# A change to a kernel

A Trainium2 kernel in Tile. Each change is traced through the code before it is run; then its result is given, and at the end why.

## The inputs

From the reference program:

~~~python
D_MODEL = 1024
BATCH = 1
SEQ = 256
DEPTH = 2
ATT_HEADS = 8
ATT_QK_DIM = 64
ATT_V_DIM = 2 * ATT_QK_DIM
ATT_QK_WIDTH = ATT_HEADS * 2 * ATT_QK_DIM
ATT_WIDTH = ATT_HEADS * ATT_V_DIM
ROPE_THETA = 10000.0
Q_BLOCK = 128
CONV_WIDTH = 1024
CONV_KERNEL = 31
DN_HEADS = 8
DN_HEAD_DIM = 128
DN_WIDTH = DN_HEADS * DN_HEAD_DIM
DN_SHORT_CONV = 4
DN_CHUNK = 64
N_BRANCHES = 3
RMS_EPS = 1e-6
LN_EPS = 1e-5
IN_WIDTHS = (ATT_QK_WIDTH, ATT_QK_WIDTH, ATT_WIDTH, ATT_WIDTH,
             2 * CONV_WIDTH, CONV_WIDTH,
             DN_WIDTH, DN_WIDTH, DN_WIDTH, DN_WIDTH, DN_HEADS, DN_HEADS,
             N_BRANCHES * D_MODEL)
IN_DIM = sum(IN_WIDTHS)
kernel_name = 'hybrid_diffattn_conformer_gdn_gated_merge'
_first_inputs = setup_inputs
_narrow_inputs = setup_inputs
~~~

The reference program's inputs, by name, type and shape:

~~~text
x: float32 [1, 256, 1024]
positions: int32 [1, 256]
norm_w: float32 [2, 1024]
w_in: float32 [2, 1024, 14352]
lam_qk: float32 [2, 4, 64]
attn_subln_w: float32 [2, 128]
w_attn_out: float32 [2, 1024, 1024]
conv_dw_w: float32 [2, 31, 1024]
conv_dw_b: float32 [2, 1024]
conv_ln_w: float32 [2, 1024]
conv_ln_b: float32 [2, 1024]
w_conv_out: float32 [2, 1024, 1024]
dn_conv_w: float32 [2, 4, 3072]
dn_a_log: float32 [2, 8]
dn_dt_bias: float32 [2, 8]
dn_norm_w: float32 [2, 128]
w_dn_out: float32 [2, 1024, 1024]
w_out: float32 [2, 1024, 1024]
final_norm_w: float32 [1024]
~~~

## The kernel

This version passes the check below. Parts that the changes do not touch are left out, as marked.

~~~python
import math
from contextlib import ExitStack
import numpy as np
import concourse.bass as bass
import concourse.tile as tile
from concourse import mybir
from concourse._compat import with_exitstack
F32 = mybir.dt.float32
F32R = mybir.dt.float32r
BF16 = mybir.dt.bfloat16
I32 = mybir.dt.int32
AF = mybir.ActivationFunctionType
ALU = mybir.AluOpType
AX = mybir.AxisListType
PSUM = bass.MemoryType.PSUM
P = 128
T = 256
D = 1024
KT = D // P
GW = 512
DEPTH = 2
KC = 2
NCH = KT // KC
NEG = -1.0e30
AQ, AK, AV, AZ = 0, 1024, 2048, 3072
CA, CG, CZ = 4096, 5120, 6144
DQ, DK, DV, DZ = 7168, 8192, 9216, 10240
BA = 11264
GATE_A, GATE_C, GATE_D = 11280, 12304, 13328
ORDER = (
    [("in", AV), ("in", AV + GW), ("in", DK), ("in", DK + GW)]
    + [("in", CG), ("in", CA)]
    + [("in", c + h * GW) for h in range(2) for c in (DQ, DV)]
    + [("in", AQ), ("in", AK), ("in", CG + GW), ("in", CA + GW)]
    + [("in", DZ), ("in", DZ + GW), ("in", AQ + GW), ("in", AK + GW)]
    + [p for h in range(2) for p in (("in", GATE_D + h * GW), ("dn", h * GW))]
    + [("in", AZ), ("in", AZ + GW)]
    + [p for h in range(2) for p in (("in", GATE_A + h * GW), ("attn", h * GW))]
    + [("in", CZ), ("in", CZ + GW)]
    + [p for h in range(2) for p in (("in", GATE_C + h * GW), ("conv", h * GW))]
    + [("out", 0), ("out", GW)]
)
NG = len(ORDER)
SIDE = 1.2
HOP = 0.2
DEEP = 1.6
LOOSE = {"V": 0.5, "S": 1.0, "G": 3.0}
FILL = 0.4
AHEAD = 3
RAW = 3
PHASE = {k: (("g", 0), ("y", 0), ("g", 1), ("y", 1)) for k in ("dn", "conv", "attn")}
SEQ = "v0 k0 t0 z0 k1 v1 q0 z1 w0 c0 x0 q1 a0 d1 w1 x1 c1 a1 d2".split()
TAPQ = 8
NV = 1
PC_DB, PC_LW, PC_LB, PC_SC, PC_SUB, PC_DNW, PC_DW = 0, 8, 16, 24, 120, 121, 122
PC_N = 122 + max(1, 2 * NV) * 31
PR_AL, PR_DT, PR_LAM = 0, 8, 16
PR_N = 272
CO_ID, CO_NW, CO_TRI, CO_BDU, CO_OFF, CO_BD, CO_E16, CO_IF = 0, 128, 144, 272, 400, 528, 536, 552
CO_NE = 584
CO_N = 600
PT_N = 4 * P
TWO_PI_PARTS = []
STALLS = None
def _two_pi_parts():
    from fractions import Fraction
    rest = Fraction(31415926535897932384626433832795028841971693993751, 10 ** 49) * 2
    parts = []
    for i in range(6):
        unit = Fraction(1, 2) ** (5 + 8 * i)
        n = int(rest / unit)
        parts.append(float(n * unit))
        rest -= n * unit
    return parts
TWO_PI_PARTS = _two_pi_parts()
@with_exitstack
def kernel_body(
    ctx: ExitStack,
    tc: tile.TileContext,
    x: bass.AP,
    x_t: bass.AP,
# ... lines 82 to 91 left out
):
    nc = tc.nc
    TE = nc.tensor
    ctx.enter_context(tc.manual_schedule(engines={
        mybir.EngineType.PE, mybir.EngineType.DVE, mybir.EngineType.Activation,
        mybir.EngineType.Pool, mybir.EngineType.SP}))
    clk = [0.0]
    busy = {"V": 0.0, "S": 0.0, "G": 0.0}
    live = [None]
    class Engine:
        def __init__(self, eng, key, fixed, per):
            self.eng, self.key, self.fixed, self.per = eng, key, fixed, per
        def __getattr__(self, op):
            def issue(*args, **kw):
                shape = (kw["in_"] if op == "tensor_reduce" else kw.get("out", args[0] if args else None)).shape
                cost = self.fixed + math.prod(shape[1:]) * self.per + (0.2 if "accum_out" in kw else 0.0)
                step = (self.key, lambda: getattr(self.eng, op)(*args, **kw), cost)
                if live[0] is not None:
                    live[0].steps.append(step)
                else:
                    step[1]()
                    busy[self.key] = max(busy[self.key], clk[0]) + cost
            return issue
    V = Engine(nc.vector, "V", 0.16, 1.045e-3)
    S = Engine(nc.scalar, "S", 0.24, 0.83e-3)
    G = Engine(nc.gpsimd, "G", 0.25, 2.4e-3)
    const = ctx.enter_context(tc.tile_pool(name="const", bufs=1))
    lay = ctx.enter_context(tc.tile_pool(name="lay", bufs=1))
    wpool = ctx.enter_context(tc.tile_pool(name="wpool", bufs=1))
    act = ctx.enter_context(tc.tile_pool(name="act", bufs=1))
    wk = ctx.enter_context(tc.tile_pool(name="wk", bufs=2))
    sm = ctx.enter_context(tc.tile_pool(name="sm", bufs=3))
    dram = ctx.enter_context(tc.tile_pool(name="dram", bufs=1, space=bass.MemoryType.DRAM))
    ps_a = ctx.enter_context(tc.tile_pool(name="ps_a", bufs=1, space=PSUM))
    def acc_tile():
        return ps_a.tile([P, GW], F32, name="acc", bufs=4)
    side = [[ps_a.tile([P, GW], F32, name=f"s{i}"), [0.0], 0] for i in range(4)]
    def ring_tile():
        best = min(side, key=lambda s: (any(s[1] is h for h in live[0].held), 1e9 if s[1][0] is None else s[1][0], s[2]))
        prev, best[1] = best[1], [None]
        best[2] += 1
        live[0].steps.append(("slot", prev, 0.0))
        live[0].held.append(best[1])
        return best[0]
    def side_tile():
        return ring_tile()
    def dn_tile():
        return ring_tile()
    def wa():
        return wk.tile([P, 4, P], F32, name="wa", bufs=4)
    def tz4():
        return wk.tile([P, 4, P], F32, name="tz", bufs=4)
    def gt():
        return wk.tile([P, 2, T], F32, name="gt", bufs=2)
    def sq_room():
        return wk.tile([P, P], F32, name="sq", bufs=1)
    def wc():
        return wk.tile([P, 2, T], F32, name="wc", bufs=4)
    def gf():
        return wk.tile([P, 4, P], F32, name="gf", bufs=2)
    def gx():
        return wk.tile([P, 4, P], F32, name="gx", bufs=2)
    def flat(ap):
        return ap.rearrange("p a b -> p (a b)")
    def h4(ap):
        return ap.rearrange("p (h d) -> p h d", h=4)
    def bc_in(ap, n):
        return ap.unsqueeze(2).to_broadcast([ap.shape[0], ap.shape[1], n])
    def bc_mid(ap, n):
        return ap.unsqueeze(1).to_broadcast([ap.shape[0], n, ap.shape[1]])
    x_keep = dram.tile([T, D], F32, name="x_keep")
    v_keep = [dram.tile([P, P], F32, name=f"v_keep{i}") for i in range(2)]
    u_keep = dram.tile([D, T], F32, name="u_keep")
    def big():
        return act.tile([P, 2, D], F32, name="big", bufs=3)
    def load_x(src):
        xt = big()
        for q in range(2):
            for t in range(2):
                qs = slice(q * GW, (q + 1) * GW)
                nc.sync.dma_start(out=xt[:, t, qs], in_=src[t * P:(t + 1) * P, qs])
        return xt
    u4 = const.tile([P, 8, T], F32, name="u4")
    wd = const.tile([P, 2, TAPQ, 4, 32], F32, name="wd")
    cst = const.tile([P, CO_N], F32, name="cst")
    ones = const.tile([P, P], F32, name="ones")
    one = const.tile([P, 1], F32, name="one")
# ... lines 179 to 182 left out
    xt = act.tile([P, KT, T], F32, name="big", bufs=3)
# ... lines 184 to 193 left out
    pos_i = const.tile([P, 2], I32, name="pos_i")
    pat = const.tile([P, PT_N], BF16, name="pat")
# ... lines 196 to 198 left out
    cosk = const.tile([P, 2, 32], F32, name="cosk")
    sink = const.tile([P, 2, 32], F32, name="sink")
    def rsqrt(xa, n, tag, room=None):
        if room is None:
            y = sm.tile([P, n], F32, name="rs_y" + tag, bufs=2)
            t = sm.tile([P, n], F32, name="rs_t" + tag, bufs=2)
# ... lines 205 to 214 left out
    def rope_tables():
        pos_f = sm.tile([P, 2], F32, name="pos_f", bufs=1)
        V.tensor_copy(out=pos_f, in_=pos_i)
        rt = wa()
        ang, kk, ab = [rt[:, i, 0:64].rearrange("p (c d) -> p c d", c=2) for i in range(3)]
        for c in range(2):
            V.tensor_scalar(out=ang[:, c, :], in0=cst[:, CO_IF:CO_IF + 32],
                            scalar1=pos_f[:, c:c + 1], scalar2=None, op0=ALU.mult)
        V.tensor_scalar(out=kk, in0=ang, scalar1=1.0 / (2.0 * math.pi), scalar2=12582912.0,
                        op0=ALU.mult, op1=ALU.add)
        V.tensor_scalar(out=kk, in0=kk, scalar1=-12582912.0, scalar2=None, op0=ALU.add)
        for part in TWO_PI_PARTS:
            V.scalar_tensor_tensor(out=ang, in0=kk, scalar=-part, in1=ang,
                                   op0=ALU.mult, op1=ALU.add)
        lim = 3.1415925
# ... lines 230 to 235 left out
    class Stream:
        def __init__(self, gen, prio):
            self.gen, self.prio, self.steps, self.held, self.marks = gen, prio, [], [], False
            self.t, self.on, self.over, self.done, self.read = clk[0], "", False, False, None
        def trace(self):
            live[0] = self
            try:
                pause = next(self.gen)
                if pause == "read":
                    self.marks = True
                elif pause:
                    self.t, self.on = max(self.t, clk[0]) + pause, ""
            except StopIteration:
                self.over = True
            live[0] = None
        def serve(self, room):
            count, used = 0, 0.0
            while True:
                if not self.steps:
                    for slot in self.held:
# ... lines 256 to 263 left out
                    self.trace()
                    if not self.steps and not self.over:
                        return count, used
                    continue
                key, act_, cost = self.steps[0]
                due = self.t + HOP if self.on != key else 0.0
                if key == "slot":
                    if act_[0] is None or act_[0] + HOP > clk[0]:
                        return count, used
                elif key in ("PE", "SP"):
                    if due > clk[0] or key == "PE" and used >= room:
                        return count, used
                    act_()
                    if key == "PE":
                        clk[0] += cost
                        used += cost
                        self.t = clk[0] + 0.1
                    else:
                        self.t = clk[0] + cost
                    self.on = key
                else:
                    start = max(busy[key], clk[0])
                    if start > clk[0] + DEEP or due > start + LOOSE[key]:
                        return count, used
                    act_()
# ... lines 289 to 292 left out
    def mm(cost, **kw):
        if live[0] is not None:
            live[0].steps.append(("PE", lambda: TE.matmul(**kw), cost))
        else:
            TE.matmul(**kw)
            clk[0] += cost
    def tr(out, in_, n=P):
        live[0].steps.append(
            ("PE", lambda: TE.transpose(out=out, in_=in_, identity=ident[0:n, 0:n]), 0.11))
    def dma(landing, **kw):
        live[0].steps.append(("SP", lambda: nc.sync.dma_start(**kw), landing))
    def add(gen, prio=1):
        s = Stream(gen, prio)
        streams.append(s)
        streams.sort(key=lambda s: s.prio)
        return s
    def pump(room=SIDE):
        lows()
        some, n = False, 1
        while n:
            n = 0
            for s in list(streams):
                c, used = s.serve(room)
                n += c
                room -= used
            some = some or n > 0
        while busy["V"] < clk[0] + FILL and next(taps_left[0], True) is None:
            pass
        return some
    def finish(*ss):
        lost = 0.0
        while not all(s.done and s.t + HOP <= clk[0] for s in ss):
            if not pump(99.0):
                clk[0] += 0.1
                lost += 0.1
                assert lost < 400.0, [(s.gen, s.steps[:1], s.t, clk[0]) for s in streams]
        note([s.gen.__name__ for s in ss], lost)
    def later(prio):
        live[0].prio = prio
        streams.sort(key=lambda s: s.prio)
    def consumed(*ss):
        lost = 0.0
        while not all(s.done or s.read is not None and s.read + HOP <= clk[0] for s in ss):
            if not pump(99.0):
                clk[0] += 0.1
                lost += 0.1
        note("psum", lost)
    def until(*ss):
        while not all(s.done for s in ss):
            yield
        me = live[0]
        me.t, me.on = max([me.t] + [s.t for s in ss]), ""
    def note(what, t):
        if STALLS is not None:
            STALLS.append((what, clk[0], t))
    taps_left = [iter(())]
    heads = {"v": (AV,), "k": (DK,), "c": (CG, CA), "q": (DQ,), "w": (DV,), "a": (AQ, AK), "z": (DZ,)}
    body = [("in", c + int(st[1]) * GW) for st in SEQ for c in heads.get(st[0], ())]
    gates = {"dn": GATE_D, "attn": GATE_A, "conv": GATE_C}
    for mat in ("dn", "attn", "conv"):
        body += [("in", {"attn": AZ, "conv": CZ}[mat] + i * GW) for i in range(2) if mat != "dn"]
        body += [("in", gates[mat] + i * GW) if kind == "g" else (mat, i * GW) for kind, i in PHASE[mat]]
    one_layer = [(ORDER.index(key), c) for key in body for c in range(NCH)]
    one_layer += [(NG - 2 + i, c) for half in range(2) for i in range(2) for c in range(2 * half, 2 * half + 2)]
    queue = [(l, g, c) for l in range(DEPTH) for g, c in one_layer]
    raws, ready = [], []
    taken = [0]
    def load():
        if len(raws) < len(queue):
            raw = wpool.tile([P, KC, GW], F32, name="w_raw", bufs=RAW)
            for kk in range(KC) if not raws else [slice(0, KC)]:
                nc.sync.dma_start(out=raw[:, kk], in_=wts[queue[len(raws)]][:, kk])
            raws.append((raw, clk[0] + 4.5))
    def prepare(cuts=1):
        if len(ready) == len(queue):
            return
        raw, there = raws[len(ready)]
        hi = wpool.tile([P, KC, GW], F32R, name="w_hi", bufs=AHEAD)
        for n in range(cuts):
            kk = slice(n * KC // cuts, (n + 1) * KC // cuts)
            busy["S"] = max(busy["S"], there)
            S.copy(out=hi[:, kk], in_=raw[:, kk])
            halves.append((len(ready), kk, busy["S"] + HOP))
        ready.append([hi, wpool.tile([P, KC, GW], F32R, name="w_lo", bufs=AHEAD), None])
    def lows(upto=-1):
        while halves and (halves[0][2] <= clk[0] + 0.3 or halves[0][0] <= upto):
            n, kk, there = halves.pop(0)
            hi, lo, _ = ready[n]
            busy["V"] = max(busy["V"], there)
            V.tensor_sub(out=lo[:, kk], in0=raws[n][0][:, kk], in1=hi[:, kk].bitcast(F32))
            ready[n][2] = busy["V"] + HOP
            if kk.stop == KC:
                load()
    halves = []
    def take(key):
        assert queue[taken[0]] == key, (queue[taken[0]], key)
        lows(taken[0])
        hi, lo, there = ready[taken[0]]
        taken[0] += 1
        if there > clk[0]:
            note("weights", there - clk[0])
            clk[0] = there
        return hi, lo
    def spent():
        for _ in range(2):
            if len(ready) < taken[0] + AHEAD:
                prepare()
    def step_b(xs, part, ps, k, t):
        (xh, xl), (hi, lo) = xs, part
        kk = k % KC
        ts = slice(t * P, (t + 1) * P)
        mm(0.227, out=ps[t], lhsT=xh[:, k, ts], rhs=hi[:, kk, :], start=(k == 0), stop=False)
        mm(0.227, out=ps[t], lhsT=xh[:, k, ts], rhs=lo[:, kk, :], start=False, stop=False)
        mm(0.227, out=ps[t], lhsT=xl[:, k, ts], rhs=hi[:, kk, :], start=False, stop=(k == KT - 1))
    def dense(l, key, step, ps, evac, need):
        consumed(*guards[-2:-1])
        for k in range(KT):
            for s in need:
                if k == 4 * s[0]:
                    finish(s[1])
            if k % KC == 0:
                part = take((l, ORDER.index(key), k // KC))
            step(part, k)
            if k == KT - 1:
                guards.append(add(evac(ps), 0))
            if k % KC == KC - 1:
                spent()
            pump()
        return guards[-1]
    guards = []
    def group_b(l, key, xs, evac, need=()):
        ps = [acc_tile() for _ in range(2)]
        def step(part, k):
            for t in range(2):
                step_b(xs, part, ps, k, t)
                if not t:
                    pump()
        return dense(l, key, step, ps, evac, need)
    def group_out(l, xs, evacs, need, split):
        consumed(*guards[-2:])
        ps = [[acc_tile() for _ in range(2)] for _ in range(2)]
        for half in range(2):
            finish(need[half])
            for i in range(2):
                ks = range(half * KT // 2, (half + 1) * KT // 2)
                parts = {}
                if split and half and i:
                    for t in range(2):
                        for k in ks:
                            if k // KC not in parts:
                                parts[k // KC] = take((l, NG - 2 + i, k // KC))
                            step_b(xs, parts[k // KC], ps[i], k, t)
                        evacs[i](ps[i], t)
                    continue
                for k in ks:
                    if k % KC == 0:
                        parts[k // KC] = take((l, NG - 2 + i, k // KC))
                    for t in range(2):
                        step_b(xs, parts[k // KC], ps[i], k, t)
                    if k == KT - 1:
                        evacs[i](ps[i])
                    if k % KC == KC - 1:
                        spent()
                    pump()
    def group_a(l, key, xs, evac, need=()):
        xh, xl = xs
        ps = [acc_tile().rearrange("p (f t) -> p f t", f=2) for _ in range(2)]
        def step(part, k):
            hi, lo = part
            kk = k % KC
            for f in range(4):
                o = ps[f // 2][:, f % 2, :]
                fs = slice(f * P, (f + 1) * P)
                last = k == KT - 1 and f % 2 == 1
                mm(0.12, out=o, lhsT=hi[:, kk, fs], rhs=xh[:, k, :], start=(k == 0 and f % 2 == 0), stop=False)
                mm(0.12, out=o, lhsT=hi[:, kk, fs], rhs=xl[:, k, :], start=False, stop=False)
                mm(0.12, out=o, lhsT=lo[:, kk, fs], rhs=xh[:, k, :], start=False, stop=last)
                if f == 1:
                    pump()
        return dense(l, key, step, ps, evac, need)
    def transpose4(src, tile_):
        tp = h4(tile_)
        for j in range(4):
            tr(tp[:, j, :], src(j))
        return tp
    def split_t(src, dh, dl, k0, t, scale=None, tile_=None):
        tp = transpose4(src, side_tile() if tile_ is None else tile_)
        oh = dh[:, k0:k0 + 4, t * P:(t + 1) * P]
        ol = dl[:, k0:k0 + 4, t * P:(t + 1) * P]
        if scale is None:
            S.copy(out=oh, in_=tp)
            V.tensor_sub(out=ol, in0=tp, in1=oh.bitcast(F32))
        else:
            S.activation(out=oh, in_=tp, func=AF.Copy, scale=scale)
            V.scalar_tensor_tensor(out=ol, in0=tp, scalar=scale, in1=oh.bitcast(F32),
                                   op0=ALU.mult, op1=ALU.subtract)
    def start_norm():
        return {
            "h": (act.tile([P, KT, T], F32R, name="h_hi"), act.tile([P, KT, T], F32R, name="h_lo")),
            "ss": sm.tile([P, 2, 2], F32, name="nss", bufs=2),
        }
    def square_half(xt, ss, q, t):
        S.activation(out=flat(wc()), in_=xt[:, t, q * GW:(q + 1) * GW], func=AF.Square,
                     accum_out=ss[:, t, q:q + 1])
    def inv_rms(ss):
        n = ss.shape[1]
        ms = sm.tile([P, n], F32, name="nms", bufs=2)
        V.tensor_reduce(out=ms, in_=ss, axis=AX.X, op=ALU.add)
        V.tensor_scalar(out=ms, in0=ms, scalar1=1.0 / D, scalar2=1e-6, op0=ALU.mult, op1=ALU.add)
        return rsqrt(ms, n, "n")
# ... lines 503 to 524 left out
    def first_part(k):
        sc = nwt[:, k:k + 1]
        xh, xl = st_n["h"]
        S.activation(out=xh[:, k, :], in_=xt[:, k, :], func=AF.Copy, scale=sc)
        V.scalar_tensor_tensor(out=xl[:, k, :], in0=xt[:, k, :], scalar=sc, in1=xh[:, k, :].bitcast(F32),
                               op0=ALU.mult, op1=ALU.subtract)
    def first_half():
        yield 1.5
        for k in range(4, KT):
            first_part(k)
            yield
    def first_squares():
        yield from until(s_f)
        sums = wc()[:, 0, :]
        for q in range(2):
            sq = wa().rearrange("p (a b) d -> p a (b d)", a=2)
            sq2 = wa().rearrange("p (a b) d -> p a (b d)", a=2)
            for n, s in enumerate((sq, sq2)):
                S.activation(out=s, in_=xt[:, 4 * q + 2 * n:4 * q + 2 * n + 2, :], func=AF.Square)
# ... lines 544 to 555 left out
        ms = sm.tile([P, 2], F32, name="nms", bufs=2)
# ... lines 557 to 568 left out
    for _ in range(8):
        TE.matmul(out=idle[:, 0:P], lhsT=ones, rhs=ones, start=True, stop=True)
    clk[0] = 5.0
    st_n = start_norm()
    for k in range(2):
# ... lines 574 to 578 left out
    prepare()
    clk[0] = 6.5
    s_f = add(first_half())
    s_r = [(1, s_f)]
    s_q = add(first_squares(), 0.1)
    for l in range(DEPTH):
        lambda_init = 0.8 - 0.6 * math.exp(-0.3 * l)
        pc = lay.tile([P, PC_N], F32, name="pc")
        nc.sync.dma_start(out=pc, in_=pch[l])
        pr = lay.tile([P, 16], F32, name="pr")
        nc.sync.dma_start(out=pr, in_=prow[l:l + 1, 0:16].to_broadcast([P, 16]))
        wb = wc()
        wb = flat(wb)[:, 0:KT * 16].rearrange("p (k n) -> p k n", n=16)
        nc.sync.dma_start(out=wb, in_=wba[l])
        H = hh, hl = st_n["h"]
        wbs = lay.tile([P, KT, 32], F32R, name="wbs")
        scw = pc[:, PC_SC:PC_SC + 96]
        dww = pc[:, PC_DW:PC_N]
        ln2 = lay.tile([P, 16], F32, name="ln2")
        ln4 = lay.tile([P, 16], F32, name="ln4")
        nwc = lay.tile([P, 2], F32, name="nwc")
        nlam = lay.tile([P, 1], F32, name="nlam")
        beta = lay.tile([P, 2, 8], F32, name="beta")
        gg = lay.tile([P, 3, 2, 16], F32, name="gg")
        ng = lay.tile([P, 16], F32, name="ng")
        eg = lay.tile([P, 16], F32, name="eg")
        neg_eg = lay.tile([P, 8], F32, name="neg_eg")
        dec = lay.tile([P, 8], F32, name="dec")
        rnh = lay.tile([P, 2], F32, name="rnh")
        rnb = lay.tile([P, T], F32, name="rnb")
        cosr = lay.tile([P, 2, 64], F32, name="cosr")
        sinr = lay.tile([P, 2, 64], F32, name="sinr")
        lamr = wc()
        lamr = flat(lamr)[:, 0:256]
        nc.sync.dma_start(out=lamr, in_=prow[l:l + 1, PR_LAM:PR_LAM + 256].to_broadcast([P, 256]))
        def params():
# ... lines 615 to 624 left out
            lamp = sm.tile([P, 2, 64], F32, name="dn_t1", bufs=1)
            lamv = lamr.rearrange("p (a b d) -> p a b d", a=2, b=2)
            V.tensor_tensor(out=lamp, in0=lamv[:, :, 0, :], in1=lamv[:, :, 1, :], op=ALU.mult)
            lams = sm.tile([P, 2], F32, name="lams", bufs=1)
            V.tensor_reduce(out=lams, in_=lamp, axis=AX.X, op=ALU.add)
            lame = sm.tile([P, 2], F32, name="lame", bufs=1)
# ... lines 631 to 633 left out
        def params_stream():
            yield 5.0
            params()
        def norm_stream():
# ... lines 638 to 640 left out
            else:
                yield from until(s_r[1][1])
                st_n["rn"] = rn = inv_rms(st_n["ss"])
            dgt = wa()
            for t in range(2):
                V.tensor_scalar(out=dgt[:, t, :], in0=ident, scalar1=rn[:, t:t + 1], scalar2=None,
                                op0=ALU.mult)
            yield
            pr_ = side_tile()
            mm(0.431, out=pr_[:, 0:T], lhsT=ones, rhs=flat(dgt)[:, 0:T], start=True, stop=True)
            S.copy(out=rnb, in_=pr_[:, 0:T])
            V.tensor_scalar(out=rnh, in0=rn, scalar1=0.5, scalar2=None, op0=ALU.mult)
        def rope_scale():
            for t in range(2):
                for half in range(2):
                    r = st_n["rn"][:, t:t + 1]
                    cols = slice(half * 32, half * 32 + 32)
                    V.tensor_scalar(out=cosr[:, t, cols], in0=cosk[:, t, :], scalar1=r, scalar2=None,
                                    op0=ALU.mult)
                    V.tensor_scalar(out=sinr[:, t, cols], in0=sink[:, t, :], scalar1=r,
                                    scalar2=2.0 * half - 1.0, op0=ALU.mult, op1=ALU.mult)
        def ba_stream():
# ... lines 663 to 678 left out
            za, zn, ze, zu, zl, zc, zr = [sm.tile([P, 2, 8], F32, name=f"sp{i}", bufs=1) for i in range(7)]
# ... lines 680 to 687 left out
            ea = sm.tile([P, 8], F32, name="ea", bufs=1)
# ... lines 689 to 711 left out
            rem = sm.tile([P, P], F32, name="dn_t1", bufs=1)[0:96]
            mid = sm.tile([96, P], BF16, name="crm", bufs=1)
# ... lines 714 to 719 left out
        vab = [vab[:, i] for i in range(2)]
        def evac_v(i):
            def f(ps):
                yield from until(s_norm)
                for t in range(2):
                    S.activation(out=vab[i][:, t, :], in_=ps[t], func=AF.Copy, scale=st_n["rn"][:, t:t + 1])
            return f
        if l:
            finish(s_r[0][1])
        s_norm = add(norm_stream(), 0.1)
        s_par = add(params_stream())
        s_ba = add(ba_stream(), 0.2)
        first = [s_r]
        s_v, s_zd, s_za, s_cz, stored, s_cv = [], [], [], [], [], {}
        gating, merging = {}, {}
        def raw_need():
            return first.pop() if first else []
        def v_group(i):
            s_v.append(group_b(l, ("in", AV + i * GW), H, evac_v(i), need=raw_need()))
        def evac_dn(hs, w, dst):
            tbase = (8, 0, 16)[w] + 4 * hs
            def rest(ps):
                yield from until(s_norm, s_par)
                css = [wc() for _ in range(2)]
                for cs, p_ in zip(css, ps):
                    V.tensor_tensor(out=cs, in0=p_, in1=bc_mid(rnb, 2), op=ALU.mult)
                yield "read"
                later((0.25 + 0.2 * hs, 1.8, 1.8)[w])
                for f, cs in enumerate(css):
                    cv = dst[:, 2 * f:2 * f + 2, :]
                    wts_ = [scw[:, (tbase + 2 * f + i) * 4:(tbase + 2 * f + i + 1) * 4] for i in range(2)]
                    for i in range(2):
                        S.activation(out=cv[:, i, :], in_=cs[:, i, :], func=AF.Copy, scale=wts_[i][:, 3:4])
                    yield
                    for s in range(1, 4):
                        for i in range(2):
                            V.scalar_tensor_tensor(out=cv[:, i, s:T], in0=cs[:, i, 0:T - s],
                                                   scalar=wts_[i][:, 3 - s:4 - s], in1=cv[:, i, s:T],
                                                   op0=ALU.mult, op1=ALU.add)
                        if s < 3:
                            yield
                    S.activation(out=cs, in_=cv, func=AF.Tanh)
                    yield
                    V.scalar_tensor_tensor(out=cv, in0=cs, scalar=1.0, in1=cv, op0=ALU.add, op1=ALU.mult)
            return rest
        def apply4(mat, rhs):
            pm = h4(dn_tile())
            for h in range(4):
                mm(0.218, out=pm[:, h, :], lhsT=mat(h), rhs=rhs(h), start=(h == 0), stop=(h == 3))
            return pm
        crow = lay.tile([96, P], BF16, name="crow")
        def dn_keys(hs, st):
            yield from until(s_ba, *s_e[hs, 0], *s_k[:hs])
            k = st["kq"][:, :, 0, :]
            st["vo"] = []
            vc = sm.tile([P, 2, 4, 16], F32, name="dn_vc", bufs=2)
            for c in range(2):
# ... lines 777 to 788 left out
                pm = apply4(lambda h: k[:, h, c * P:(c + 1) * P], lambda h: k[:, h, c * P:(c + 1) * P])
                kk = gf()
                V.tensor_tensor(out=kk, in0=pm, in1=e, op=ALU.mult)
                vd = gf()
                G.tensor_tensor(out=vd, in0=kk, in1=bc_mid(bdu, 4), op=ALU.mult)
                V.tensor_reduce(out=vc[:, c], in_=vd.rearrange("p h (b i) -> p h i b", b=8),
                                axis=AX.X, op=ALU.add)
                vo = wk.tile([P, 4, P], F32, name=f"dn_vo{c}", bufs=2)
                G.tensor_tensor(out=vo, in0=kk, in1=bc_mid(offm, 4), op=ALU.mult)
                st["vo"].append(vo)
                yield
            vcf = vc.rearrange("p c h i -> p (c h) i")
            ssd = sm.tile([P, 8, 16], F32, name="dn_t1", bufs=1)
            V.tensor_tensor(out=ssd, in0=vcf, in1=bc_mid(eye16, 8), op=ALU.mult)
            sse = sm.tile([P, 8], F32, name="sse", bufs=2)
            V.tensor_reduce(out=sse, in_=ssd, axis=AX.X, op=ALU.add)
            V.tensor_scalar(out=sse, in0=sse, scalar1=1e-6, scalar2=None, op0=ALU.add)
            gam = sm.tile([P, 2, 4], F32, name="gam", bufs=2)
            V.reciprocal(out=gam.rearrange("p c h -> p (c h)"), in_=sse)
            V.tensor_tensor(out=gam, in0=gam, in1=beta[:, :, 4 * hs:4 * hs + 4], op=ALU.mult)
            ngam = sm.tile([P, 2, 4], F32, name="ngam", bufs=2)
# ... lines 810 to 813 left out
            nrep = act.tile([P, 16, 8, 16], F32, name=("y_hi", "t8")[hs], bufs=(1, 2)[hs])
            rs = rsqrt(sse, 8, "k")
            nk = sm.tile([P, 8], F32, name="nk", bufs=2)
# ... lines 817 to 826 left out
            z = sm.tile([P, 8, 16], F32, name="dn_z", bufs=1)
            V.tensor_copy(out=z, in_=bc_mid(eye16, 8))
            for i in range(1, 16):
                t1 = sm.tile([P, 8, 16], F32, name="dn_t1", bufs=1)
                V.tensor_tensor(out=t1[:, :, 0:i + 1], in0=z[:, :, 0:i + 1],
                                in1=nrep[:, 0:i + 1, :, i].rearrange("p j c -> p c j"), op=ALU.mult)
                V.tensor_reduce(out=z[:, :, i:i + 1], in_=t1[:, :, 0:i + 1], axis=AX.X, op=ALU.add)
                if i % 3 == 0 or i == 7:
                    yield 6.0 if i == 7 else None
            if hs == 0:
                yield "read"
            st["di"], st["mv"], st["m2"] = [], [], []
            dm = act.tile([P, 2, 2, 4, P], F32, name="t8", bufs=2)
# ... lines 840 to 846 left out
            for c in range(2):
# ... lines 848 to 862 left out
                mq = wk.tile([P, 4, P], F32, name=f"dn_vo{c}", bufs=2)
# ... lines 864 to 868 left out
        def dn_queries(hs, st):
            yield from until(*s_e[hs, 1])
            while "nk" not in st:
                yield
            kq = st["kq"]
# ... lines 874 to 888 left out
            sse = sm.tile([P, 8], F32, name="sseq", bufs=2)
            V.tensor_scalar(out=sse, in0=pss[:, 0:8], scalar1=1e-6, scalar2=None, op0=ALU.add)
            rs = rsqrt(sse, 8, "q")
            fq = sm.tile([P, 8], F32, name="fq", bufs=2)
# ... lines 893 to 900 left out
        def dn_values(hs, st):
            yield from until(*s_e[hs, 2], *s_x[:hs])
            while "nk" not in st:
                yield
            vv, nk = st["vv"], st["nk"]
            st["rr"] = []
            for c in range(2):
                tp = transpose4(lambda h: vv[:, h, c * P:(c + 1) * P], dn_tile())
                r = wk.tile([P, 4, P], F32, name=f"dn_r{c}", bufs=1)
                V.tensor_tensor(out=r, in0=tp, in1=bc_in(nk[:, 4 * c:4 * c + 4], P), op=ALU.mult)
                st["rr"].append(r)
                yield
        def dn_x(hs, st, prev):
# ... lines 914 to 916 left out
            so = sm.tile([P, 2, 4], F32, name="so", bufs=2)
            for c in range(2):
# ... lines 919 to 940 left out
                if c == 0:
# ... lines 942 to 946 left out
                    s1 = wk.tile([P, 4, P], F32, name="dn_s1", bufs=1)
# ... lines 948 to 973 left out
        pt_all = act.tile([P, 2, 2, 4, P], F32, name="y_lo")
        sts = [{}, {}]
        od = [act.tile([P, 2, D], F32, name="o_d")]
        s_k, s_x = [], []
        s_e = {(hs, w): [] for hs in range(2) for w in range(3)}
        def k_group(hs):
            sts[hs]["kq"] = big().rearrange("p a (h t) -> p (a h) t", h=4).rearrange(
                "p (w h) t -> p h w t", w=2)
            s_e[hs, 0].append(group_a(l, ("in", DK + hs * GW), H, evac_dn(hs, 0, sts[hs]["kq"][:, :, 0, :]),
                    need=raw_need()))
            s_k.append(add(dn_keys(hs, sts[hs]), 0.3 + 0.1 * hs))
        us = []
        def c_groups(s):
            tgs = []
            def evac_g(ps):
                yield from until(s_norm)
                tgs.extend(gt() for _ in range(2))
                for f, tg in enumerate(tgs):
                    V.tensor_tensor(out=tg, in0=ps[f], in1=bc_mid(rnb, 2), op=ALU.mult)
                for tg in tgs:
                    S.activation(out=tg, in_=tg, func=AF.Tanh, scale=0.5)
                for tg in tgs:
                    V.scalar_tensor_tensor(out=tg, in0=tg, scalar=1.0, in1=bc_mid(rnb, 2),
                                           op0=ALU.add, op1=ALU.mult)
            def evac_u(ps):
                yield from until(s_g)
                u = wk.tile([P, 4, T], F32, name="c_u", bufs=2)
# ... lines 1001 to 1005 left out
                stored.append(s)
                if s == 0 and NV:
                    taps_left[0] = conv_steps()
                if s == 0 and NV < 2:
                    s_cv[NV] = add(conv_load(NV))
            s_g = group_a(l, ("in", CG + s * GW), H, evac_g)
            group_a(l, ("in", CA + s * GW), H, evac_u)
        ac = act.tile([P, 8, T], F32, name="c_acc")
        def conv_steps():
            for ct in range(0, 2 * NV, 2):
                for i in range(2):
                    S.activation(out=ac[:, ct + i, :], in_=us[0][:, ct + i, :], func=AF.Identity,
# ... lines 1018 to 1020 left out
                for sh in range(1, 31):
                    for i in range(2):
                        w0 = (ct + i) * 31 + 30 - sh
                        V.scalar_tensor_tensor(out=ac[:, ct + i, sh:T], in0=us[0][:, ct + i, 0:T - sh],
                                               scalar=dww[:, w0:w0 + 1], in1=ac[:, ct + i, sh:T],
                                               op0=ALU.mult, op1=ALU.add)
                        yield
        def conv_load(n):
            dma(0.1, out=wd.rearrange("p f q j c -> p (f q j c)"), in_=cwd[l, n - NV])
            while len(stored) <= n // 2:
                yield
            yield 3.0
            for i in range(4):
                dma(0.1 if i < 3 else 6.0, out=u4[32 * i:32 * i + 32, :, i:T],
                    in_=u_keep[n * 2 * P:(n + 1) * 2 * P, 0:T - i].rearrange("(g c) t -> c g t", c=32))
        s_co = []
        def conv_out(ps, f, ct):
            S.activation(out=ac[:, ct, :], in_=ps[:, f, :], func=AF.Identity, scale=0.5,
                         bias=pc[:, PC_DB + ct:PC_DB + ct + 1])
            yield
        def conv_group(n):
            while n not in s_cv:
                finish(guards[-1])
            finish(s_cv[n])
# ... lines 1045 to 1057 left out
        def q_group(hs):
            s_e[hs, 1].append(group_a(l, ("in", DQ + hs * GW), H, evac_dn(hs, 1, sts[hs]["kq"][:, :, 1, :])))
            sts[hs]["sq"] = add(dn_queries(hs, sts[hs]))
        def dv_group(hs):
            if hs:
                finish(sts[0]["sv"])
            sts[hs]["vv"] = wk.tile([P, 4, T], F32, name="vv", bufs=1)
            s_e[hs, 2].append(group_a(l, ("in", DV + hs * GW), H, evac_dn(hs, 2, sts[hs]["vv"])))
            sts[hs]["sv"] = add(dn_values(hs, sts[hs]))
        def x_start(hs):
            s_x.append(add(dn_x(hs, sts[hs], (s_k[hs], sts[hs]["sq"], sts[hs]["sv"])), 0.5))
        ats = [{"r0": None}, {"r0": None}]
        def evac_rope(ras):
            def f(ps):
                yield from until(s_tab[0])
                for t in range(2):
                    pv = ps[t].rearrange("p (g d) -> p g d", d=64)
                    ra = wa().rearrange("p h (w d) -> p (h w) d", w=2)
                    V.tensor_tensor(out=ra, in0=pv, in1=bc_mid(cosr[:, t, :], 8), op=ALU.mult)
                    rb = wa().rearrange("p h (w d) -> p (h w) d", w=2)
                    for half in range(2):
                        a, b = half * 32, (1 - half) * 32
                        V.tensor_tensor(out=rb[:, :, a:a + 32], in0=pv[:, :, b:b + 32],
                                              in1=bc_mid(sinr[:, t, a:a + 32], 8), op=ALU.mult)
                    G.tensor_tensor(out=ra, in0=ra, in1=rb, op=ALU.add)
                    ras.append(ra)
                    yield
            return f
        def rope_stream(ras, dT, scale, s_ev):
            yield from until(s_ev)
            for t in range(2):
                rf = flat(ras[t])
                tp = transpose4(lambda h: rf[:, h * P:(h + 1) * P], side_tile())
                S.activation(out=dT[:, :, t * P:(t + 1) * P], in_=tp, func=AF.Copy, scale=scale)
                yield
        def attention(hs, qT, kT, prev):
            yield from until(*prev, *s_a[:hs], *s_v)
            va = vab[hs]
            r0 = sm.tile([P, 2, 4], F32, name="a_r0", bufs=2)
            so = sm.tile([P, 2, 4], F32, name="so2", bufs=2)
            def scores(blk, pr_):
# ... lines 1099 to 1110 left out
                for m in range(2):
                    nmx = sm.tile([P, 2], F32, name=f"nmx{m}", bufs=2)
                    V.tensor_reduce(out=nmx, in_=scs[m], axis=AX.X, op=ALU.max, negate=True)
                    nmxs.append(nmx)
                for ii in range(2):
                    h = 2 * pr_ + ii
                    pe = wk.tile([P, 2, T], F32, name="a_pe", bufs=2)[:, :, 0:e]
                    sums = sm.tile([P, 2], F32, name="a_sum", bufs=3)
# ... lines 1119 to 1121 left out
                    rec = sm.tile([P, 2], F32, name="a_rec", bufs=3)
                    V.reciprocal(out=rec, in_=sums)
                    V.tensor_copy(out=r0[:, blk, h:h + 1], in_=rec[:, 0:1])
                    rr1 = sm.tile([P, 1], F32, name="a_rr", bufs=3)
# ... lines 1126 to 1131 left out
            def weigh(blk, pr_, pes):
                e = (blk + 1) * P
                ats_ = []
                for ii in range(2):
                    tp = dn_tile()
                    for kb in range(blk + 1):
                        tr(tp[:, kb * P:(kb + 1) * P], pes[ii][:, 0, kb * P:(kb + 1) * P])
                    at = wk.tile([P, T], F32, name="a_at", bufs=2)[:, 0:e]
                    S.copy(out=at, in_=tp[:, 0:e])
                    ats_.append(at)
                return ats_
            def combine(blk, pr_, ats_):
                po = dn_tile()[:, 0:2 * P].rearrange("p (h d) -> p h d", h=2)
                for ii in range(2):
                    h = 2 * pr_ + ii
                    for kb in range(blk + 1):
                        mm(0.218, out=po[:, ii, :], lhsT=ats_[ii][:, kb * P:(kb + 1) * P],
                           rhs=va[:, kb, h * P:(h + 1) * P],
                           start=(ii == 0 and kb == 0), stop=(ii == 1 and kb == blk))
                return po
            units = [(blk, p) for blk in (1, 0) for p in range(2)]
# ... lines 1153 to 1178 left out
        def qk_groups(hs):
            if hs == 0:
                consumed(s_k[0])
                qk = act.tile([P, 2, 4, T], F32, name="y_hi")
            else:
                qk = act.tile([P, 2, 4, T], F32, name="t8", bufs=2)
# ... lines 1185 to 1191 left out
        def evac_z(out_list):
            def f(ps):
                yield from until(s_norm)
                out_list.extend(tz4() for _ in range(2))
                for t, tz in enumerate(out_list):
                    S.activation(out=flat(tz), in_=ps[t], func=AF.Tanh, scale=rnh[:, t:t + 1])
                for t, tz in enumerate(out_list):
                    V.scalar_tensor_tensor(out=flat(tz), in0=flat(tz), scalar=1.0, in1=ps[t],
                                           op0=ALU.add, op1=ALU.mult)
            return f
        def z_stream(i, t, o, tzs, ro, col, y, prev):
            yield from until(*prev)
            if not y:
                y.extend(act.tile([P, KT, T], F32R, name=n) for n in ("y_hi", "y_lo"))
            rv = sm.tile([P, 4], F32, name="zrv", bufs=4)
# ... lines 1207 to 1214 left out
        zds = [[], []]
        def dz_group(i):
            s_zd.append(group_b(l, ("in", DZ + i * GW), H, evac_z(zds[i])))
        s_tab = []
        def tables_stream():
            if l == 0:
                rope_tables()
            yield from until(s_norm)
            rope_scale()
        def tables(_):
            s_tab.append(add(tables_stream()))
        steps = {"v": v_group, "k": k_group, "c": c_groups, "q": q_group, "w": dv_group, "x": x_start,
                 "a": qk_groups, "z": dz_group, "t": tables, "d": conv_group}
        for step in SEQ:
            if step == "a1":
                finish(s_x[0])
            steps[step[0]](int(step[1]))
        yd = []
        s_z = [(i, add(z_stream(i, t, lambda t, i: od[0][:, t, i * GW:(i + 1) * GW], zds[i],
                            lambda i=i: sts[i]["ro"], 1, yd, (s_x[i], s_x[1], s_zd[i], s_a[0])), 0.55))
               for i in range(2) for t in range(2)]
        def y_phase(gate, mat, y, after=None):
            gts = [[], []]
            def evac_gate(i):
                def f(ps):
                    yield from until(s_norm)
                    for t in range(2):
                        g = flat(gt())
                        S.activation(out=g, in_=ps[t], func=AF.Tanh, scale=rnh[:, t:t + 1])
                        gts[i].append(g)
                return f
            def evac_y(i):
                def f(ps):
                    yield from until(gating[mat, i], *merging.get(i, ()))
                    outs = [merged[:, t, i * GW:(i + 1) * GW] for t in range(2)]
                    for t in range(2):
                        V.scalar_tensor_tensor(out=outs[t] if mat == "dn" else gts[i][t], in0=gts[i][t],
                                               scalar=1.0, in1=ps[t], op0=ALU.add, op1=ALU.mult)
                    if mat != "dn":
                        for t in range(2):
                            G.tensor_tensor(out=outs[t], in0=outs[t], in1=gts[i][t], op=ALU.add)
                return f
            for kind, i in PHASE[mat]:
                if kind == "g":
                    gating[mat, i] = group_b(l, ("in", gate + i * GW), H, evac_gate(i))
                else:
                    merging[i] = (group_b(l, (mat, i * GW), y[0], evac_y(i), need=y[1]),)
                if after is not None:
                    after(kind, i)
        pieces = [ac[:, 2 * n:2 * n + 2, :] for n in range(4)]
        tcs = []
        s_ln = []
        yc = []
        def ln_stream():
            while len(s_co) < 8 - 2 * NV:
                yield
            yield from until(*s_co)
# ... lines 1272 to 1281 left out
            mm(0.431, out=pmu[:, 0:T], lhsT=ones, rhs=rsum[:, 0, :], start=True, stop=True)
            mu = flat(gx())[:, 0:T]
            S.copy(out=mu, in_=pmu[:, 0:T])
            yield
# ... lines 1286 to 1298 left out
            yield
            var = flat(gx())[:, 0:T]
            V.tensor_scalar(out=var, in0=pvar[:, 0:T], scalar1=1.0 / D, scalar2=1e-5, op0=ALU.mult, op1=ALU.add)
            room = flat(gx())
            rv = rsqrt(var, T, None, (room[:, 0:T], room[:, T:2 * T]))
            for n, pz in enumerate(pieces):
# ... lines 1305 to 1314 left out
        def ln_out(n):
            while len(s_cz) <= n // 2:
                yield
            yield from until(s_ln[0], s_cz[n // 2], *s_a)
            if not yc:
                yc.extend([act.tile([P, KT, T], F32R, name="t8", bufs=2) for _ in range(2)])
            uc = pieces[n]
            G.tensor_tensor(out=uc, in0=uc, in1=tcs[n], op=ALU.mult)
            oh = yc[0][:, 2 * n:2 * n + 2, :]
            S.copy(out=oh, in_=uc)
            V.tensor_sub(out=yc[1][:, 2 * n:2 * n + 2, :], in0=uc, in1=oh.bitcast(F32))
            yield
# ... lines 1327 to 1329 left out
        def last_conv(kind, i):
            if kind == "g" and not i:
                conv_group(3)
        y_phase(GATE_D, "dn", (yd, s_z), last_conv)
        def evac_cz(ps):
            yield from until(s_norm)
            tzs = [tz4().rearrange("p (a h) d -> p a (h d)", a=2) for _ in range(2)]
            ths = [wc() for _ in range(2)]
            for f in range(2):
                V.tensor_tensor(out=tzs[f], in0=ps[f], in1=bc_mid(rnb, 2), op=ALU.mult)
            for f in range(2):
                S.activation(out=ths[f], in_=tzs[f], func=AF.Tanh, scale=0.5)
            for f in range(2):
                V.scalar_tensor_tensor(out=tzs[f], in0=ths[f], scalar=1.0, in1=tzs[f],
                                       op0=ALU.add, op1=ALU.mult)
            tcs.extend(tzs)
# ... lines 1346 to 1355 left out
        def merged_stream(i, mhl):
            yield from until(*merging[i])
            for t in range(2):
                split_t(lambda j: merged[:, t, i * GW + j * P:i * GW + (j + 1) * P], *mhl, 4 * i, t, 0.5,
                        tile_=side_tile() if t == 0 else dn_tile())
                yield
        mhl = []
        s_m = []
        def after_conv(kind, i):
            if kind == "y":
                if not i:
                    mhl.extend([act.tile([P, KT, T], F32R, name=n) for n in ("o_d", "c_acc")])
                s_m.append(add(merged_stream(i, mhl)))
        y_phase(GATE_A, "attn", (ya, s_z))
        for s in range(2):
            s_cz.append(group_a(l, ("in", CZ + s * GW), H, evac_cz))
        y_phase(GATE_C, "conv", (yc, [(n / 2, s) for n, s in enumerate(s_lo)]), after_conv)
        if not last:
            st_o = start_norm()
            ss_o = st_o["ss"]
        else:
            ss_o = [sm.tile([P, 1, 2], F32, name="nso", bufs=2) for _ in range(2)]
            nw = wk.tile([P, D], F32, name="vv", bufs=1)
            nc.sync.dma_start(out=nw, in_=fnw.to_broadcast([P, D]))
            res = [wk.tile([P, D], F32, name="c_u", bufs=2) for _ in range(2)]
        def evac_out(i):
            hs_ = slice(i * GW, (i + 1) * GW)
            def f(ps, *only):
                for t in only or range(2):
                    xs = xt[:, t, hs_]
                    V.tensor_tensor(out=xs, in0=ps[t], in1=xs, op=ALU.add)
                    if not last:
                        nc.sync.dma_start(out=x_keep[t * P:(t + 1) * P, hs_], in_=xs)
                        if t:
                            s_r.append((i, add(raw_half(xt, l + 1, st_o, i))))
                        continue
                    S.activation(out=flat(wc()), in_=xs, func=AF.Square, accum_out=ss_o[t][:, 0, i:i + 1])
                    if i == 0:
                        V.tensor_tensor(out=res[t][:, hs_], in0=xs, in1=nw[:, hs_], op=ALU.mult)
                        continue
                    rn = inv_rms(ss_o[t])
                    V.tensor_tensor(out=res[t][:, hs_], in0=xs, in1=nw[:, hs_], op=ALU.mult)
                    for q in range(2):
                        part = res[t][:, q * GW:(q + 1) * GW]
                        if q == 0:
                            S.activation(out=part, in_=part, func=AF.Copy, scale=rn)
                        else:
                            V.tensor_scalar(out=part, in0=part, scalar1=rn, scalar2=None, op0=ALU.mult)
                        (nc.sync, nc.scalar)[q].dma_start(
                            out=out[t * P:(t + 1) * P, q * GW:(q + 1) * GW], in_=part)
# ... lines 1406 to 1416 left out
    same = (p[:, None] // 16) == (p[None, :] // 16)
# ... lines 1418 to 1425 left out
def _patterns():
    import ml_dtypes
    f = np.float32
    p = np.arange(P)
    c = np.zeros((P, PT_N), f)
    c[:, 0:16] = (p[:, None] % 32) == np.arange(16)[None, :]
    c[:, P:2 * P] = np.eye(P, dtype=f)
    c[:, 2 * P:3 * P] = np.where(p[:, None] <= p[None, :], f(0), f(NEG))
    c[:, 3 * P:4 * P] = np.where(p[:, None] < p[None, :], f(NEG), f(0))
    return c.astype(ml_dtypes.bfloat16)
def kernel(**inputs):
    import concourse.bacc as _bacc
    from concourse.bass_utils import run_bass_kernel_spmd as _run
    a = {k: np.asarray(v) for k, v in inputs.items()}
    mats = {"in": a["w_in"], "dn": a["w_dn_out"], "attn": a["w_attn_out"],
            "conv": a["w_conv_out"], "out": a["w_out"]}
    wts = np.empty((DEPTH, NG, NCH, P, KC, GW), np.float32)
    for l in range(DEPTH):
        for g, (m, c) in enumerate(ORDER):
            blk = mats[m][l][:, c:c + GW]
            wts[l, g] = blk.reshape(NCH, KC, P, GW).transpose(0, 2, 1, 3)
    wba = np.ascontiguousarray(
        a["w_in"][:, :, BA:BA + 16].reshape(DEPTH, KT, P, 16).transpose(0, 2, 1, 3))
    def chan(v, n):
        return v.reshape(DEPTH, -1, n, P).transpose(0, 3, 2, 1).reshape(DEPTH, P, -1)
    pch = np.concatenate(
        [chan(a["conv_dw_b"], 8), chan(a["conv_ln_w"], 8),
         chan(a["conv_ln_b"], 8), chan(a["dn_conv_w"], 24),
         chan(a["attn_subln_w"], 1), chan(a["dn_norm_w"], 1),
         chan(a["conv_dw_w"][:, :, :max(1, 2 * NV) * P], max(1, 2 * NV))], axis=2)
    taps = np.zeros((DEPTH, 4 * TAPQ, D), np.float32)
    taps[:, :31] = a["conv_dw_w"][:, ::-1]
    taps = taps[:, :, 2 * NV * P:].reshape(DEPTH, TAPQ, 4, 4 - NV, 2, 4, 32)
    cwd = np.zeros((DEPTH, 4 - NV, 4, 32, 2, TAPQ, 4, 32), np.float32)
    for c in range(32):
        cwd[:, :, :, c, :, :, :, c] = taps[..., c].transpose(0, 3, 2, 4, 1, 5)
    cwd = cwd.reshape(DEPTH, 4 - NV, P, 2 * TAPQ * 4 * 32)
    prow = np.concatenate(
        [a["dn_a_log"], a["dn_dt_bias"],
# ... lines 1465 to 1475 left out
    for name, v in arrays.items():
        v = np.ascontiguousarray(v)
        feed[f"in_{name}"] = v
        aps.append(nc.dram_tensor(f"in_{name}", v.shape, mybir.dt.from_np(v.dtype), kind="ExternalInput").ap())
    aps.append(nc.dram_tensor("out_0", (T, D), F32, kind="ExternalOutput").ap())
# ... lines 1481 to 1485 left out
~~~

## The check

Each version is built for the chip and then run in the instruction-level simulator with its race detector on. The run must end, and the outputs must be finite and agree with the reference within bounds. A version can fail by a data race, a semaphore race, a deadlock, NaN or inf, wrong values, a read of memory that it has not written, or a refusal by the build. The simulator fills memory that was never written with NaN and refuses most reads of bytes that still belong to an earlier tile. Tile gives a tile its slot at its first write; tiles of one tag take their slots in the order in which the code first writes them, while other ready work may be reordered; a deadlock over slots is found when the kernel is built.

## Change 1, to the kernel above

~~~diff
--- before.py
+++ after.py
@@ -48,10 +48,11 @@
 FILL = 0.4
 AHEAD = 3
 RAW = 3
-PHASE = {k: (("g", 0), ("y", 0), ("g", 1), ("y", 1)) for k in ("dn", "conv", "attn")}
-SEQ = "v0 k0 t0 z0 k1 v1 q0 z1 w0 c0 x0 q1 a0 d1 w1 x1 c1 a1 d2".split()
+PHASE = {k: (("g", 0), ("y", 0), ("g", 1), ("y", 1)) for k in ("conv", "attn")}
+PHASE["dn"] = (("g", 0), ("g", 1), ("y", 0), ("y", 1))
+SEQ = "v0 k0 t0 z0 k1 v1 q0 w0 c0 x0 q1 d0 w1 x1 d1 a0 c1 z1 a1 d2".split()
 TAPQ = 8
-NV = 1
+NV = 0
 PC_DB, PC_LW, PC_LB, PC_SC, PC_SUB, PC_DNW, PC_DW = 0, 8, 16, 24, 120, 121, 122
 PC_N = 122 + max(1, 2 * NV) * 31
 PR_AL, PR_DT, PR_LAM = 0, 8, 16
@@ -142,7 +143,7 @@
     def tz4():
         return wk.tile([P, 4, P], F32, name="tz", bufs=4)
     def gt():
-        return wk.tile([P, 2, T], F32, name="gt", bufs=2)
+        return wk.tile([P, 2, T], F32, name="gt", bufs=4)
     def sq_room():
         return wk.tile([P, P], F32, name="sq", bufs=1)
     def wc():
@@ -373,10 +374,12 @@
             busy["S"] = max(busy["S"], there)
             S.copy(out=hi[:, kk], in_=raw[:, kk])
             halves.append((len(ready), kk, busy["S"] + HOP))
-        ready.append([hi, wpool.tile([P, KC, GW], F32R, name="w_lo", bufs=AHEAD), None])
+        ready.append([hi, None, None])
     def lows(upto=-1):
-        while halves and (halves[0][2] <= clk[0] + 0.3 or halves[0][0] <= upto):
+        while halves and halves[0][0] < taken[0] + 2 and (halves[0][2] <= clk[0] + 0.3 or halves[0][0] <= upto):
             n, kk, there = halves.pop(0)
+            if kk.start == 0:
+                ready[n][1] = wpool.tile([P, KC, GW], F32R, name="w_lo", bufs=2)
             hi, lo, _ = ready[n]
             busy["V"] = max(busy["V"], there)
             V.tensor_sub(out=lo[:, kk], in0=raws[n][0][:, kk], in1=hi[:, kk].bitcast(F32))
@@ -744,7 +747,7 @@
                 for cs, p_ in zip(css, ps):
                     V.tensor_tensor(out=cs, in0=p_, in1=bc_mid(rnb, 2), op=ALU.mult)
                 yield "read"
-                later((0.25 + 0.2 * hs, 1.8, 1.8)[w])
+                later((0.25 + 0.2 * hs, 0.7, 0.7)[w])
                 for f, cs in enumerate(css):
                     cv = dst[:, 2 * f:2 * f + 2, :]
                     wts_ = [scw[:, (tbase + 2 * f + i) * 4:(tbase + 2 * f + i + 1) * 4] for i in range(2)]
~~~

### Trace

1. The diff, in order.
 - `PHASE["dn"]` becomes g0, g1, y0, y1. It touches the order of `body`, the `gt` tiles and the `acc` banks.
 - `SEQ` moves z1, a0 and d1 later and adds d0.
 - `NV` goes 1 to 0. It touches `PC_N`, `cwd`, `taps_left`, `s_cv` and the `s_co` count.
 - `gt` bufs go 2 to 4.
 - `w_lo` is made in `lows`, with bufs 2 in place of 3, under a new guard `halves[0][0] < taken[0] + 2`.
 - `later` priorities for w=1 and w=2 go from 1.8 to 0.7.

2. Weight order. `body` and the step loop both iterate `SEQ` and `PHASE`. With dn, `body` gives GATE_D 0, GATE_D 512, dn 0, dn 512, and `y_phase` walks the same tuple. The `assert queue[taken[0]] == key` therefore sees matching keys. z1 yields DZ+512 and a0 yields AQ, AK in both. This closes.

3. Shapes for NV=0. `PC_N` = 122 + 31 = 153. On the host, `chan(conv_dw_w[:, :, :128], 1)` gives 31 columns and the rest gives 8+8+8+96+1+1 = 122, so 153 agrees. `taps` reshapes 1024 into 4·2·4·32 = 1024. `cwd` has 4 entries, indexed `n - NV` = 0..3. All in range.

4. Who starts the convolution? In `evac_u`, `stored.append(0)` runs, `NV` is false so `taps_left[0]` stays `iter(())`, and `NV < 2` adds `s_cv[0]`. In `pump`, `next(taps_left[0], True)` returns True, which is not None, so the loop ends. `conv_load(0)` finds `len(stored)` 1 > 0. d0 comes after c0 and its `while n not in s_cv` finishes the last guard, the `evac_u` stream if still needed. `conv_load(2)` waits for two stored entries. c1 precedes d2, so that wait is met.

5. Is every part of `ac` written? The groups are d0, d1, d2 and `conv_group(3)` from `last_conv`, which fires on g with i=0 once. Four groups of two channel tiles match the count `8 - 2 * NV` = 8 in `ln_stream`. The body of `conv_group` is partly left out; on its printed part the four calls replace the three calls and the tap loop. Channel tiles 0 and 1 now come from PE through `conv_out`. `us[0]` is no longer read by taps, which only frees `c_u` earlier.

6. Space. `gt` adds 2·2048 = 4096 bytes per partition. `w_lo` is 2·512·4 = 4096 bytes and loses one slot. `pc` shrinks by 31·4 = 124 bytes. Growth is nil or negative.

7. `gt` order. dn g0 takes two, dn g1 takes two, and four slots hold them until y0 and y1 read them. The dn branch of `evac_y` writes `merged`, whose first writer stays dn. The attn gates come after two AZ groups, and `consumed(*guards[-2:-1])` has by then passed the dn y1 evacuation. Accumulators: each group takes two of four banks, and the guard before last must be consumed, so g0, g1 and y0 rotate. y0 waits on `gating["dn", 0]`, already issued. No cycle appears here.

8. Does `take` ever return None for lo? `lows(taken[0])` forces all halves with index up to `taken[0]`, and that index is below `taken[0] + 2`. The tile is made when `kk.start == 0`, which is the first cut for cuts 1 or 2. Later cuts find it in `ready[n][1]`. Lo is always written before its matmul.

9. Does `prepare` run past `raws`? `spent` reaches index taken+2, whose raw is loaded after sub taken-1, already forced by `take`. `w_hi` index taken+2 takes the slot of taken-1 after that part is through. Closed.

10. Does `w_lo` with two slots hold? `take` of index j sets taken = j+1, so the guard admits j+2, which needs the slot of j. In `group_b` the part has matmuls k0 t0, k0 t1, k1 t0, k1 t1 at 0.68 each, with pumps between. `spent` issued the copy of hi j+2 at the part's start; its half is due near 1.09+0.2 = 1.29, admitted from about clk 0.99. The sub can thus be issued at the pump at 1.36 while k1 still has to read lo j. DVE then waits for PE matmuls issued later.

11. Is that a cycle? The k1 matmuls need only hi j, lo j and H, all older. A cycle needs a PE step Y put before the last k1 matmul, waiting on a vector step X put behind the sub. `serve` issues Y only when `self.t + HOP` has passed. The sub is modelled at 1.23, X at 0.2 to 0.7, plus 0.2: Y is due 1.6 to 2.1 after the sub, at about 3.0 or later, while the last pump before k1 t1 is at 2.04. Without side work the cycle is shut out.

12. With side work, `room` allows about 1.2 per pump. Side matmuls of 1.0 or more between sub and last pump could let Y in. `serve` and `dn_x` are partly left out, so the printed lines neither show nor exclude such a spot. Scalar and vector backlog push the sub and X later, which helps.

13. `group_out`. Under `split` two parts stay held over both t passes, but nothing is pumped there. The evacuation puts only vector, scalar and DMA work behind a sub, and the t=1 matmuls wait on none of it. `finish` inside `dense` runs at even k, between parts, when lo j has all its readers issued. Both close.

14. `later` 0.7 against 0.5 for `dn_x` changes only the service order. `s_k[:hs]` and `finish(sts[0]["sv"])` still order the single `vv` and the `t8` tiles. Data edges are tracked by Tile, so no race arises from the order.

15. Weighing. No missing writer, shape error or space growth is found. The riskiest access is the first write of `w_lo` j+2 while lo j is still read; the line that mostly closes it is `due = self.t + HOP if self.on != key else 0.0` with its compare against `clk[0]`. A slot deadlock at build is the remaining possibility. The forecast leans to a pass, with limited confidence.

Verdict before the run: it passes the check (chance of passing: 60 in 100).

### Result

The version deadlocked.

~~~text
DeadlockException: Deadlock detected!
Tile w_raw_2502 (needed by I-2503, InstDMACopy from kernel.py::365) is waiting for a slot of tag 'w_raw' (without tag= or offset=, a tile's tag is its name) of pool 'wpool' (bufs=3); all of that tag's slots are held by w_raw_2334, w_raw_2380, w_raw_2417.
Tile w_lo_2500 (needed by I-2501, InstTensorTensor from kernel.py::109) is waiting for a slot of tag 'w_lo' (without tag= or offset=, a tile's tag is its name) of pool 'wpool' (bufs=2); all of that tag's slots are held by w_lo_2378, w_lo_2415.
Tile w_hi_2544 (needed by I-2545, InstTensorCopy from kernel.py::109) is waiting for a slot of tag 'w_hi' (without tag= or offset=, a tile's tag is its name) of pool 'wpool' (bufs=3); all of that tag's slots are held by w_hi_2349, w_hi_2395, w_hi_2479.
If the tiles on a line above must be live at the same time, raise bufs= for their tag or give some of them another tag.
  line 1484, in kernel: with tile.TileContext(nc) as tc:
~~~

## Trying a fix

Step 10 found the premature write: the sub I-2501 (kernel.py::109) wants a third `w_lo` while w_lo_2378 and w_lo_2415 hold both. `taken[0] + 2` admits part j+2 during part j; step 12's side work likely closes the wait. A repair can hold that sub until part j's matmuls are issued.

~~~diff
--- before.py
+++ after.py
@@ -377,5 +377,5 @@
         ready.append([hi, None, None])
     def lows(upto=-1):
-        while halves and halves[0][0] < taken[0] + 2 and (halves[0][2] <= clk[0] + 0.3 or halves[0][0] <= upto):
+        while halves and halves[0][0] < taken[0] + 1 and (halves[0][2] <= clk[0] + 0.3 or halves[0][0] <= upto):
             n, kk, there = halves.pop(0)
             if kk.start == 0:
~~~

During part j `taken[0]` is j+1, so only lo j+1 may be written, in the slot of j-1, whose matmuls are all issued. `take` still forces index `taken[0]`, and `spent` still finds its raw tile. The split passes of `group_out` hold exactly two parts. Space is unchanged. Subs come later in the vector order, and the moved streams could still hide a second slot deadlock in left-out lines; that is the main doubt. Chance of passing: 80 in 100.

The patched version passed the check.

The run confirms the cause as far as this cycle goes: with `taken[0] + 1` the build finishes and the check passes, though the patched version was not run on a chip. "likely closes the wait" rests partly on left-out lines and stays unproven. The patch cures the fault. It gives up the early subtraction of j+2, even in the `pump` after part j's last matmul; `bufs=AHEAD` is another place to mend, untried here, and it would take back the 4096 bytes that the change saved on `w_lo`.

## Why change 1 failed

The code's queue order and slot rule decide: on a hand-ordered schedule, if the new tile's first write is issued before the last reader of the slot's old tile, the writer's queue can block a step that the reader's queue waits for. Before the change, `w_lo` had `bufs=AHEAD`. With three slots, part A+2 took the slot of A-1, whose matmuls were all issued before A+2 was prepared.

On a chip. The build stops while the instructions are being ordered, so no program exists and nothing reaches a chip.

The trace in hindsight. Steps 10 to 12 reached the right place, and step 12 let it go. It said the printed lines "neither show nor exclude such a spot". They leave room for it: `def pump(room=SIDE)` with `SIDE = 1.2` calls `lows()` first and then serves side matmuls, and `serve` tests `used >= room` before each one.

With the trace's own figures, the subtraction goes out at 1.36. Side work of 1.2 in that pump brings the clock to 2.56, and the next 0.68 brings it to 3.24. A step due at about 3.0 can then be served before the last matmul of the part. Step 11's bound of 2.04 therefore held only without side work, and nothing in the printed code forbids side work.

Step 15 named `w_lo` as the riskiest access and `due = self.t + HOP` as the line that mostly closes it. That line paces issue by a modelled clock and does not order slot reuse. Step 4 also slipped, without bearing on the fault: in the new `SEQ` q1 stands between c0 and d0, so `guards[-1]` at d0 is the evacuation of q1 and not the `evac_u` stream. The sound question was whether every reader of the old tile is issued before the new write. Three slots guaranteed that; with two slots the guard has to, and in the patched version it does.

To carry over. When a change cuts the slots of a prefetched tile on a hand-ordered schedule, check that every reader of the slot's old tile is issued before the new tile's first write, or else that no remaining reader waits, directly or through its queue, for anything queued behind that write. If side work can be issued between that write and a remaining reader, a cost-model delay does not rule out a cycle.
